# A change to a kernel

A Trainium2 kernel in Tile. Each change is traced through the code before it is run; then its result is given, and at the end why.

## The inputs

From the reference program:

~~~python
D_MODEL = 1024
BATCH = 1
SEQ = 256
DEPTH = 2
GRID_W = 64
CTX_LEN = 256
D_FF = 2816
N_SUB = 3
N_MOD = 3 * N_SUB
FFN_HALF = 0.5
NORM_EPS = 1e-6
ROPE_THETA = 10000.0
DEEP_ALPHA = (2 * DEPTH) ** 0.25
DEEP_BETA = (8 * DEPTH) ** -0.25
A_HEADS = 8
A_KV = 2
A_HD = 64
WINDOW = 128
BLOCK = 128
B_HEADS = 4
B_DK = 128
B_DV = 128
CONV_K = 5
CHUNK = 64
C_HEADS = 8
C_KV = 2
C_HD = 128
Q_BLOCK = 128
N_EVEN = (DEPTH + 1) // 2
N_ODD = DEPTH // 2
A_Q = A_HEADS * A_HD
A_KVW = A_KV * A_HD
B_QK = B_HEADS * B_DK
B_VW = B_HEADS * B_DV
B_QKV = 2 * B_QK + B_VW
AB_SIZES = (A_Q, A_KVW, A_KVW, B_QKV, B_VW, B_HEADS, B_HEADS, B_HEADS, B_HEADS)
AB_IN = A_Q + 2 * A_KVW + B_QKV + B_VW + 4 * B_HEADS
AB_OUT = A_Q + B_VW
C_IN = C_HEADS * C_HD + 2 * C_KV * C_HD
C_OUT = C_HEADS * C_HD
kernel_name = 'hybrid_dit_window_delta_axial_gqa'
_drawn_inputs = setup_inputs
def setup_inputs(seed: int = 0) -> dict:
    key = jax.random.key(seed)
    ks = jax.random.split(key, 24)
    f32 = jnp.float32
    nrm = lambda k, shape, sc: jax.random.normal(k, shape, f32) * sc
    dt = jnp.exp(jax.random.uniform(ks[13], (N_EVEN, 2, B_HEADS), f32, np.log(1e-3), np.log(1e-1)))
    return {
        'x': nrm(ks[0], (BATCH, SEQ, D_MODEL), 1.0),
        'c': nrm(ks[1], (BATCH, D_MODEL), 1.0),
        'ctx': nrm(ks[2], (BATCH, CTX_LEN, D_MODEL), 1.0),
        'c_ctx': nrm(ks[3], (D_MODEL,), 1.0),
        'ada_w': nrm(ks[4], (DEPTH, D_MODEL, N_MOD * D_MODEL), 0.5 * D_MODEL ** -0.5),
        'ada_b': nrm(ks[5], (DEPTH, N_MOD * D_MODEL), 0.02),
        'ln_g': 1.0 + nrm(ks[6], (DEPTH, N_SUB, D_MODEL), 0.02),
        'ln_b': nrm(ks[7], (DEPTH, N_SUB, D_MODEL), 0.02),
        'ffn_w_gu': nrm(ks[8], (DEPTH, 2, D_MODEL, 2 * D_FF), D_MODEL ** -0.5),
        'ffn_w_down': nrm(ks[9], (DEPTH, 2, D_FF, D_MODEL), DEEP_BETA * D_FF ** -0.5),
        'ab_w_in': nrm(ks[10], (N_EVEN, D_MODEL, AB_IN), D_MODEL ** -0.5),
        'ab_conv_w': nrm(ks[11], (N_EVEN, CONV_K, B_QKV), CONV_K ** -0.5),
        'ab_a_log': jnp.log(jax.random.uniform(ks[12], (N_EVEN, 2, B_HEADS), f32, 1.0, 16.0)),
        'ab_dt_bias': dt + jnp.log(-jnp.expm1(-dt)),
        'ab_gnorm': 1.0 + nrm(ks[14], (N_EVEN, B_DV), 0.02),
        'ab_sink': nrm(ks[15], (N_EVEN, A_HEADS), 0.5),
        'ab_w_out': nrm(ks[16], (N_EVEN, AB_OUT, D_MODEL), DEEP_BETA * AB_OUT ** -0.5),
        'c_w_in': nrm(ks[17], (N_ODD, D_MODEL, C_IN), D_MODEL ** -0.5),
        'c_q_norm': 1.0 + nrm(ks[18], (N_ODD, C_HD), 0.02),
        'c_k_norm': 1.0 + nrm(ks[19], (N_ODD, C_HD), 0.02),
        'c_w_out': nrm(ks[20], (N_ODD, C_OUT, D_MODEL), DEEP_BETA * C_OUT ** -0.5),
    }
def setup_inputs(seed=0):
    import zlib
    import numpy as np
    out = dict(_drawn_inputs(seed))
    spreads = {}
    factors = {'ctx': 5.439,
     'c_ctx': 2.86,
     'ada_b': 7.157,
     'ab_a_log': 7.827,
     'ab_dt_bias': 4.274,
     'ab_gnorm': 29.69,
     'ab_sink': 64.0,
     'c_q_norm': 25.892,
     'c_k_norm': 24.262}
    for name, (base, spread) in spreads.items():
        noise = np.random.default_rng([zlib.crc32(name.encode()), seed]).standard_normal(out[name].shape)
        drawn = base * np.exp(spread * noise) if base else spread * noise
        out[name] = __import__('jax').numpy.asarray(drawn.astype(out[name].dtype))
    for name, factor in factors.items():
        out[name] = (out[name] * factor).astype(out[name].dtype)
    return out
~~~

## The kernel

This version passes the check below. Parts that the changes do not touch are left out, as marked.

~~~python
from contextlib import ExitStack, contextmanager
import numpy as np
import concourse.bass as bass
import concourse.tile as tile
from concourse import mybir
from concourse._compat import with_exitstack
from concourse.masks import make_identity
F32 = mybir.dt.float32
F32R = mybir.dt.float32r
AF = mybir.ActivationFunctionType
ALU = mybir.AluOpType
AX = mybir.AxisListType
PSUM = bass.MemoryType.PSUM
DRAM = bass.MemoryType.DRAM
D = 1024
KD = 8
TOK = 512
LAT = 256
DFF = 2816
NFF = 22
# ... lines 21 to 28 stand in the diff
    def __init__(self, ctx, tc, io):
        self.ctx, self.tc, self.nc, self.io = ctx, tc, tc.nc, io
        pool = lambda name, bufs=1, **kw: ctx.enter_context(tc.tile_pool(name=name, bufs=bufs, **kw))
        self.pool = pool
        self.const = pool("const")
        self.res = pool("res")
        self.dram = pool("dram", space=DRAM)
        self.wr_bufs, self.ws_bufs = WR_BUFS, WS_BUFS
        self.dbg = None
# ... lines 38 to 46 stand in the diff
        return self.ps.tile([128, 512], F32, tag=tag, name=name or tag, bufs=self.ps_bufs[tag])
    def setup(self):
        nc, c, io = self.nc, self.const, self.io
        self.ident = c.tile([128, 128], F32, name="ident")
        make_identity(nc, self.ident)
        self.mhalf = c.tile([128, 16], F32, name="mhalf")
        nc.gpsimd.memset(self.mhalf, -0.5)
        self.phalf = c.tile([128, 16], F32, name="phalf")
        nc.gpsimd.memset(self.phalf, 0.5)
        self.st = c.tile([128, KD, 32], F32, name="st")
        nc.gpsimd.memset(self.st, 0.0)
        self.cols = c.tile([128, 18, KD, 2], F32, name="cols")
        self.lncol = c.tile([128, 2, 6, KD], F32, name="lncol")
        self.r = self.res.tile([128, 4, D], F32, tag="r", name="r")
        self.new_ht()
        self.gsc = self.dram.tile([6, 2, D], F32, name="gsc")
        cc = c.tile([16, 128], F32, name="cc")
        nc.sync.dma_start(out=cc[0:8], in_=io["c"].rearrange("a (k p) -> (a k) p", p=128))
        nc.sync.dma_start(out=cc[8:16], in_=io["c_ctx"].rearrange("(k p) -> k p", p=128))
        nc.scalar.activation(out=cc, in_=cc, func=AF.Silu)
        pt = self.bank("x")
        nc.tensor.transpose(out=pt[:, 0:16], in_=cc, identity=self.ident[:16, :16])
        nc.vector.tensor_copy(
            out=self.st[:, :, 0:2], in_=pt[:, 0:16].rearrange("p (j k) -> p k j", j=2)
        )
        lg = c.tile([96, 128], F32, name="lg")
        nc.scalar.dma_start(out=lg[0:48], in_=io["ln_g"].rearrange("a b (k p) -> (a b k) p", p=128))
        nc.scalar.dma_start(out=lg[48:96], in_=io["ln_b"].rearrange("a b (k p) -> (a b k) p", p=128))
        pt = self.bank("x")
        nc.tensor.transpose(out=pt[:, 0:96], in_=lg, identity=self.ident[:96, :96])
        nc.vector.tensor_copy(out=self.lncol.rearrange("p a b k -> p (a b k)"), in_=pt[:, 0:96])
    def ada_steps(self, u, startup=False):
        nc, io = self.nc, self.io
# ... lines 80 to 82 left out
        def begin():
            br = self.adp.tile([128, 512], F32, tag="br", name="br", bufs=1)
            nc.gpsimd.memset(br, 0.0)
            for g in range(4):
                l, s = ls[g // 2]
                o = s * D + (g % 2) * 512
                nc.gpsimd.dma_start(
                    out=br[32 * g:32 * g + 2, :], in_=io["ada_b"][l, o:o + 512].partition_broadcast(2)
                )
            state["br"] = br
            state["pt"] = self.bank("x", "pada")
        def step(k):
            if k == 0:
                begin()
            if startup and k >= 2 and k < 6:
                wa = self.wts.tile([128, 2048], F32, tag="wr", name="wa", bufs=self.wr_bufs)
            else:
                wa = self.adp.tile([128, 2048], F32, tag="wa", name="wa", bufs=2)
            aw = io["ada_w"]
            if ls[0][0] == ls[1][0]:
                l, s = ls[0]
                nc.sync.dma_start(out=wa, in_=aw[l, k * 128:(k + 1) * 128, s * D:s * D + 2048])
            else:
                for h, (l, s) in enumerate(ls):
                    nc.sync.dma_start(
                        out=wa[:, h * D:(h + 1) * D], in_=aw[l, k * 128:(k + 1) * 128, s * D:(s + 1) * D]
                    )
            for g in range(4):
                nc.tensor.matmul(
                    out=state["pt"][32 * g:32 * g + 32, :],
                    lhsT=self.st[:, k, :],
# ... lines 114 to 118 left out
        def end():
            rows = self.adp.tile([128, 512], F32, tag="rows", name="rows", bufs=1)
            nc.vector.tensor_tensor(out=rows, in0=state["pt"], in1=state["br"], op=ALU.add)
            if any(m % 3 != 2 for m in mats):
                pt2 = self.bank("x", "padat")
# ... lines 124 to 133 left out
            for mi, m in enumerate(mats):
# ... lines 135 to 141 left out
    def load_gate(self, sub, lat_only=False):
        nc = self.nc
        self.gate = self.row.tile([128, 2, D], F32, tag="gate", name="gate", bufs=1)
        for j in range(1 if lat_only else 2):
            nc.gpsimd.dma_start(
                out=self.gate[:, j, :], in_=self.gsc[sub, j, :].partition_broadcast(128)
            )
# ... lines 149 to 157 stand in the diff
        shift, scale = self.cols[:, m], self.cols[:, m + 1]
        A = self.const.tile([128, KD, 2], F32, tag="mA", name="mA", bufs=2)
        B = self.const.tile([128, KD, 2], F32, tag="mB", name="mB", bufs=2)
        nc.vector.tensor_scalar(out=A, in0=scale, scalar1=1.0, scalar2=None, op0=ALU.add)
        if sub == 0:
            nc.vector.tensor_copy(out=B, in_=shift)
        else:
            g = self.lncol[:, 0, sub - 1].unsqueeze(2).to_broadcast([128, KD, 2])
            b = self.lncol[:, 1, sub - 1].unsqueeze(2).to_broadcast([128, KD, 2])
            nc.vector.tensor_tensor(out=B, in0=A, in1=b, op=ALU.mult)
            nc.vector.tensor_tensor(out=B, in0=B, in1=shift, op=ALU.add)
            nc.vector.tensor_tensor(out=A, in0=A, in1=g, op=ALU.mult)
        self.mA, self.mB = A, B
    def transpose_tb(self, j):
        nc = self.nc
        t0 = j * LAT
        for k2 in range(KD // 2):
            pt = self.bank("dn", "ptr")
            for kk in range(2):
                k = 2 * k2 + kk
                for tb in range(2):
                    nc.tensor.transpose(
                        out=pt[:, kk * 256 + tb * 128:kk * 256 + tb * 128 + 128],
                        in_=self.r[:, 2 * j + tb, k * 128:(k + 1) * 128],
                        identity=self.ident,
                    )
            for kk in range(2):
                k = 2 * k2 + kk
                src = pt[:, kk * 256:(kk + 1) * 256]
                a, b = self.mA[:, k, j:j + 1], self.mB[:, k, j:j + 1]
                hi, lo = self.hi[:, k, t0:t0 + LAT], self.lo[:, k, t0:t0 + LAT]
                h32 = self.row.tile([128, LAT], F32, tag="h32", name="h32", bufs=3)
                if kk == 0:
                    nc.scalar.activation(out=hi, in_=src, func=AF.Identity, scale=a, bias=b)
                    nc.vector.tensor_scalar(out=h32, in0=src, scalar1=a, scalar2=b, op0=ALU.mult, op1=ALU.add)
                    eng = nc.gpsimd
                else:
# ... lines 195 to 201 stand in the diff
        st = self.const.tile([128, 2, 6], F32, tag="bns", name="bns", bufs=4)
        for h in range(2):
            nc.vector.bn_stats(out=st[:, h, :], in_=x[:, h * 512:(h + 1) * 512])
        mv = self.const.tile([128, 4], F32, tag="mv", name="mv", bufs=4)
        nc.vector.bn_aggr(out=mv[:, 0:2], in_=st)
        nc.vector.tensor_scalar(out=mv[:, 2:3], in0=mv[:, 1:2], scalar1=EPS, scalar2=None, op0=ALU.add)
        nc.gpsimd.tensor_tensor(out=mv[:, 3:4], in0=mv[:, 2:3], in1=self.mhalf[:, 0:1], op=ALU.pow)
# ... lines 209 to 218 stand in the diff
        t = self.wts.tile([128, 2048], F32, tag="wr", name="wr", bufs=self.wr_bufs)
        v = t[:, 0:a * b].rearrange("p (a b) -> p a b", a=a)
        (eng or self.nc.sync).dma_start(out=v, in_=src)
        return v
    def split_w(self, raw):
        a, b = raw.shape[1], raw.shape[2]
        nc = self.nc
        hi = self.wts.tile([128, 1024], F32R, tag="wh", name="wh", bufs=self.ws_bufs)
        lo = self.wts.tile([128, 1024], F32R, tag="wl", name="wl", bufs=self.ws_bufs)
        hv = hi[:, 0:a * b].rearrange("p (a b) -> p a b", a=a)
        lv = lo[:, 0:a * b].rearrange("p (a b) -> p a b", a=a)
        nc.scalar.activation(out=hv, in_=raw, func=AF.Copy)
        nc.vector.tensor_tensor(out=lv, in0=raw, in1=hv.bitcast(F32), op=ALU.subtract)
        return hv, lv
# ... lines 233 to 237 left out
    def proj(self, pt, hv, lv, rg, m=128):
        t0, t1 = rg
        for k in range(KD):
            self.mm3(
                pt[0:m, t0:t1], (hv[:, k, 0:m], lv[:, k, 0:m]),
                (self.hi[:, k, t0:t1], self.lo[:, k, t0:t1]), k == 0, k == KD - 1,
            )
    def ffn(self, sub, lat_only=False, fill=()):
        nc, io, tc = self.nc, self.io, self.tc
        l, i = sub // 3, (sub % 3) // 2
        wgu = io["ffn_w_gu"][l, i].rearrange("(k p) f -> p k f", p=128)
        wdn = io["ffn_w_down"][l, i].rearrange("(k p) f -> p k f", p=128)
        NT = LAT if lat_only else TOK
# ... lines 251 to 288 stand in the diff
            for k0 in range(0, nk, 4):
                n = min(4, nk - k0)
                raw = self.load_w(w[:, k0:k0 + n, dh * 512:(dh + 1) * 512])
                for a in range(0, n, 2):
                    b = min(a + 2, n)
# ... lines 294 to 309 stand in the diff
        rv = self.r[:, t, ds]
        tm = self.row.tile([128, 512], F32, tag="tm", name="tm", bufs=2)
        nc.vector.scalar_tensor_tensor(
# ... lines 313 to 355 stand in the diff
        nc.vector.tensor_copy(out=self.identR, in_=self.ident)
        self.maskR = c.tile([P, 2, P], F32R, name="maskR")
        self.tri = c.tile([P, 2, P], F32, name="tri")
        tmp = self.tmp("m")[:, 0:P]
        for d in range(2):
            sg = 1 if d == 0 else -1
            nc.gpsimd.memset(tmp, 0.0)
            nc.gpsimd.affine_select(
                out=tmp, in_=tmp, pattern=[[sg, P]], compare_op=ALU.is_ge, fill=-1e30, base=0, channel_multiplier=-sg,
            )
            nc.vector.tensor_copy(out=self.maskR[:, d], in_=tmp)
            nc.gpsimd.memset(self.tri[:, d], 1.0)
            nc.gpsimd.affine_select(
                out=self.tri[:, d], in_=self.tri[:, d],
                pattern=[[sg, P]], compare_op=ALU.is_ge, fill=0.0, base=0, channel_multiplier=-sg,
# ... lines 371 to 374 left out
        V = nc.vector
# ... lines 376 to 378 left out
        cw = self.tmp("m")[0:60, 0:P]
        nc.scalar.dma_start(out=cw, in_=io["ab_conv_w"][0].rearrange("j (k p) -> (j k) p", p=P))
        pt = self.bank("x", "pcw")
        nc.tensor.transpose(out=pt[:, 0:60], in_=cw, identity=self.ident[:60, :60])
        self.cw = c.tile([P, 5, 12], F32, name="cwc")
        nc.vector.tensor_copy(out=self.cw.rearrange("p j k -> p (j k)"), in_=pt[:, 0:60])
        self.hd = c.tile([P, 2, 8], F32, name="hd")
        nc.gpsimd.dma_start(out=self.hd[:, 0], in_=io["ab_a_log"][0].rearrange("d h -> (d h)").partition_broadcast(P))
        nc.gpsimd.dma_start(out=self.hd[:, 1], in_=io["ab_dt_bias"][0].rearrange("d h -> (d h)").partition_broadcast(P))
        self.gn = c.tile([P, 1], F32, name="gn")
        nc.gpsimd.dma_start(out=self.gn, in_=io["ab_gnorm"][0].rearrange("(p o) -> p o", o=1))
        self.sink = c.tile([P, 8], F32, name="sink")
# ... lines 391 to 397 stand in the diff
        return self.tp.tile([128, 512], F32, tag=tag, name=tag, bufs=self.tp_bufs[tag])
    def sm(self, shape, name):
        return self.abc.tile(shape, F32, name=name)
    def ab_gates(self, w):
        nc, P = self.nc, 128
        sm = self.sm
        raw = self.load_w(w[:, :, 2816:2832])
        hv, lv = self.split_w(raw)
        pt = self.bank("x", "pg")
        self.proj(pt, hv, lv, (0, TOK), m=16)
        gf = self.tmp("m")[0:16, :]
        nc.vector.tensor_copy(out=gf, in_=pt[0:16, :])
        pt = self.bank("x", "pgt")
        for tb in range(4):
# ... lines 412 to 416 left out
        V = nc.vector
        sh = [P, 4, 8]
        y, u, s, q, beta, g = (sm(sh, n) for n in ("gy", "gu", "gs", "gq", "beta", "gg"))
        bc = lambda v: v.unsqueeze(1).to_broadcast(sh)
        nc.scalar.activation(out=beta, in_=gt[:, :, 0:8], func=AF.Exp, scale=-1.0)
        V.tensor_tensor(out=y, in0=gt[:, :, 8:16], in1=bc(self.hd[:, 1]), op=ALU.add)
        V.scalar_tensor_tensor(out=u, in0=y, scalar=-1.0, in1=y, op0=ALU.mult, op1=ALU.min)
# ... lines 424 to 426 left out
        V.tensor_scalar(out=beta, in0=beta, scalar1=1.0, scalar2=None, op0=ALU.add)
        V.reciprocal(out=beta, in_=beta)
        V.tensor_scalar(out=s, in0=u, scalar1=2.0, scalar2=None, op0=ALU.add)
        V.reciprocal(out=s, in_=s)
        V.tensor_tensor(out=s, in0=s, in1=u, op=ALU.mult)
        V.tensor_tensor(out=u, in0=s, in1=s, op=ALU.mult)
        V.tensor_scalar(out=q, in0=u, scalar1=1.0 / 19, scalar2=None, op0=ALU.mult)
        for n in (17, 15, 13, 11, 9, 7, 5, 3):
            V.scalar_tensor_tensor(out=q, in0=q, scalar=1.0 / n, in1=u, op0=ALU.add, op1=ALU.mult)
        V.scalar_tensor_tensor(out=q, in0=q, scalar=1.0, in1=s, op0=ALU.add, op1=ALU.mult)
        V.tensor_scalar(out=y, in0=y, scalar1=0.0, scalar2=None, op0=ALU.max)
        V.scalar_tensor_tensor(out=y, in0=q, scalar=2.0, in1=y, op0=ALU.mult, op1=ALU.add)
        V.scalar_tensor_tensor(out=g, in0=y, scalar=-1.0, in1=bc(ea), op0=ALU.mult, op1=ALU.mult)
        self.beta = beta
        pt = self.bank("x", "pgc")
# ... lines 442 to 455 left out
        V.tensor_tensor(out=self.ekt, in0=gl, in1=gc, op=ALU.subtract)
# ... lines 457 to 459 left out
        V.tensor_scalar(out=self.negegc, in0=self.negegc, scalar1=-1.0, scalar2=None, op0=ALU.mult)
        self.gc = gc
        pt = self.bank("x", "pgr")
        for tb in range(4):
            nc.tensor.transpose(out=pt[0:8, tb * P:(tb + 1) * P], in_=gc[:, tb, :], identity=self.ident)
        self.gr = self.abc.tile([64, 512], F32R, name="gr")
        nc.gpsimd.memset(self.gr.bitcast(F32), 0.0)
        V.tensor_copy(out=self.gr[0:8, :], in_=pt[0:8, :])
        V.tensor_tensor(
            out=self.gr[32:40, :], in0=pt[0:8, :], in1=self.gr[0:8, :].bitcast(F32), op=ALU.subtract
        )
    def ab_conv(self, pt, ch, dst):
        nc = self.nc
        a = self.tmp("cacc")
        w = lambda j: self.cw[:, j, ch:ch + 1]
        nc.scalar.activation(out=a, in_=pt, func=AF.Copy, scale=w(2))
        av = a.rearrange("p (s t) -> p s t", s=2)
        pv = pt.rearrange("p (s t) -> p s t", s=2)
        for j in (0, 1, 3, 4):
            o = j - 2
            t0, t1 = max(0, -o), LAT - max(0, o)
            nc.vector.scalar_tensor_tensor(
                out=av[:, :, t0:t1], in0=pv[:, :, t0 + o:t1 + o], scalar=w(j), in1=av[:, :, t0:t1],
                op0=ALU.mult, op1=ALU.add,
            )
        return nc.scalar.activation(out=dst, in_=a, func=AF.Silu)
    def ab_tok(self, src, name):
        pt = self.bank("x", name)
        for tb in range(4):
# ... lines 489 to 492 left out
    def ab_ssq(self, pt, out):
        nc = self.nc
        sq = self.tmp("sq")
        nc.scalar.activation(out=sq, in_=pt, func=AF.Square)
        nc.vector.tensor_reduce(out=out, in_=sq.rearrange("p (t x) -> p t x", t=4), axis=AX.X, op=ALU.add)
    def ab_pow(self, out, in_, e, scale=None):
        nc = self.nc
        n = int(np.prod(in_.shape[1:]))
        ex = {-0.5: self.mhalf, 0.5: self.phalf}[e]
        nc.gpsimd.tensor_tensor(out=out, in0=in_, in1=ex[:, 0:n].rearrange("p (t h) -> p t h", h=in_.shape[2]), op=ALU.pow)
    def mixer_ab(self):
        nc, io, tc, P = self.nc, self.io, self.tc, 128
        V = nc.vector
        w = io["ab_w_in"][0].rearrange("(k p) f -> p k f", p=P)
        L = self.long
        self.ab_setup()
        self.ab_gates(w)
        skT = L.tile([P, 4, TOK], F32, name="skT")
        sqT = L.tile([P, 2, 4, TOK], F32, name="sqT")
        skt = L.tile([P, 4, 4, P], F32, name="skt")
        vt = L.tile([P, 4, 4, P], F32, name="vt")
        zT = L.tile([P, 4, TOK], F32, name="zT")
# ... lines 515 to 518 left out
        def chunks(c0, fn):
            for p in range(2):
                raw = self.load_w(w[:, :, c0 + 256 * p:c0 + 256 * p + 256])
                for x in range(2):
                    hv, lv = self.split_w(raw[:, :, x * P:(x + 1) * P])
                    pt = self.bank("pm", "pproj")
                    self.proj(pt, hv, lv, (0, TOK))
                    fn(2 * p + x, pt)
        def on_k(h, pt):
            silus.append(self.ab_conv(pt, 4 + h, skT[:, h, :]))
            pk = self.ab_tok(skT[:, h, :], "pkt")
            nc.scalar.activation(out=skt[:, :, h, :], in_=pk.rearrange("p (t x) -> p t x", t=4), func=AF.Copy)
            self.ab_ssq(pk, ssk[:, :, h])
        def on_q(h, pt):
            silus.append(self.ab_conv(pt, h, sqT[:, 0, h, :]))
# ... lines 534 to 536 left out
        def on_v(h, pt):
            vT = self.tmp("vT")
            silus.append(self.ab_conv(pt, 8 + h, vT))
# ... lines 540 to 545 left out
        V.tensor_scalar(out=ssk, in0=ssk, scalar1=EPS, scalar2=None, op0=ALU.add)
        self.ab_pow(rk, ssk, -0.5)
        self.ab_pow(rki, ssk, 0.5)
        V.tensor_tensor(out=rk, in0=rk, in1=rk, op=ALU.mult)
# ... lines 550 to 554 left out
        V.tensor_tensor(out=aek, in0=a2, in1=self.ekt, op=ALU.mult)
        chunks(768, on_q)
        V.tensor_scalar(out=ssq, in0=ssq, scalar1=EPS, scalar2=None, op0=ALU.add)
        self.ab_pow(rq, ssq, -0.5)
        V.tensor_scalar(out=rq, in0=rq, scalar1=float(P) ** -0.5, scalar2=None, op0=ALU.mult)
# ... lines 560 to 608 left out
        W = self.sp.tile([P, 32, 32], F32, tag="ws", name="W", bufs=2)
        X = self.sp.tile([P, 32, 32], F32, tag="ws", name="X", bufs=2)
# ... lines 611 to 625 left out
    def ab_rest_proj(self):
        nc, io, P = self.nc, self.io, 128
        V = nc.vector
# ... lines 629 to 643 left out
        kk = [self.abc.tile([P, 2, 2, P], F32, name=f"kk{i}") for i in range(1)]
# ... lines 645 to 661 left out
        for p in (2, 0, 1):
            raw = self.load_w(w[:, :, 256 * p:256 * p + 256])
            ws = [self.split_w(raw[:, 4 * x:4 * x + 4, :]) for x in range(2)]
            pts = []
# ... lines 666 to 704 left out
    def attn_a(self):
        nc, P = self.nc, 128
        V = nc.vector
        for tb in (2, 3, 0, 1):
            sl = slice(tb * P, (tb + 1) * P)
            k0 = 0 if tb < 2 else LAT
            nk = TOK - k0
            nb = nk // P
            for c in range(4):
                pO = self.bank("o", "pOa")
                for half in range(2):
# ... lines 716 to 728 left out
                    st = self.abc.tile([P, 8], F32, tag="ast", name="ast", bufs=4)
# ... lines 730 to 760 left out
    def delta_inverse(self):
        nc, P = self.nc, 128
        V = nc.vector
# ... lines 764 to 766 left out
            t = self.wts.tile([P, 4, 4, P], F32, tag="wr", name=f"Xd{d}", bufs=AB_WR)
# ... lines 768 to 775 left out
        for h in range(4):
            for d in range(2):
# ... lines 778 to 783 left out
                bt = self.tmp("xdt")
# ... lines 785 to 787 left out
                pN = self.bank("n", "pN")
# ... lines 789 to 792 left out
                N = self.tmp("N")
                nc.scalar.activation(out=N, in_=pN, func=AF.Copy)
                Z = xT
                for it in range(3):
                    pZ = self.bank("n", "pZ")
# ... lines 798 to 802 left out
                    Zn = C if it == 2 else self.tmp("Z").rearrange("p (t x) -> p t x", t=4)
                    V.tensor_tensor(
                        out=Zn, in0=xT, in1=pZ.rearrange("p (t x) -> p t x", t=4), op=ALU.subtract
                    )
                    Z = Zn
    def delta_scan(self):
        nc, P = self.nc, 128
        V = nc.vector
        hs = lambda t, h: t[:, h * P:(h + 1) * P]
        order = ((2, 3, 0, 1), (3, 2, 1, 0))
        S = [None, None]
        Sd = []
        pO, cnt = {}, {}
        zero = self.abc.tile([P, P], F32R, name="zeroR")
        V.tensor_scalar(out=zero, in0=self.ident, scalar1=0.0, scalar2=None, op0=ALU.mult)
        for s in range(4):
            for d in range(2):
                tb = order[d][s]
                sl = slice(tb * P, (tb + 1) * P)
                if tb not in pO:
                    pO[tb] = self.bank("O", f"pO{tb}")
# ... lines 824 to 831 left out
                else:
                    pk = self.bank("ks", "pks")
                    z = self.tmp("z")
                    for h in range(4):
                        nc.tensor.matmul(out=hs(pk, h), lhsT=self.skT[:, h, sl], rhs=hs(S[d], h), start=True, stop=True)
                    for h in range(4):
                        V.scalar_tensor_tensor(
                            out=hs(z, h), in0=hs(pk, h), scalar=self.negegc[:, tb, us[h]:us[h] + 1],
                            in1=self.vt[:, tb, h, :], op0=ALU.mult, op1=ALU.add,
# ... lines 841 to 846 left out
                pY = self.bank("y", "pY")
                va, vs = self.tmp("va"), self.tmp("vs")
                for h in range(4):
                    nc.tensor.matmul(out=hs(pY, h), lhsT=self.AT[:, us[h], tb, :], rhs=hs(z, h), start=True, stop=True)
                for h in range(4):
# ... lines 852 to 856 left out
                    nc.scalar.activation(
                        out=hs(va, h), in_=hs(pY, h), func=AF.Copy, scale=self.a2[:, tb, us[h]:us[h] + 1]
                    )
                if s < 3:
                    pS = self.bank("u", "pSu")
                    for h in range(4):
                        nc.tensor.matmul(out=hs(pS, h), lhsT=self.skt[:, tb, h, :], rhs=hs(vs, h), start=True, stop=True)
                    if s == 0:
                        Sd.append(self.sp.tile([P, 2, TOK], F32, tag="ws", name=f"S{d}", bufs=2))
# ... lines 866 to 868 left out
                    else:
                        for h in range(4):
                            V.scalar_tensor_tensor(
                                out=hs(Sn, h), in0=hs(S[d], h), scalar=self.egl[:, tb, us[h]:us[h] + 1],
                                in1=hs(pS, h), op0=ALU.mult, op1=ALU.add,
# ... lines 874 to 881 left out
                if cnt[tb] == 2:
                    self.delta_out(tb, pO.pop(tb))
    def delta_out(self, tb, pO):
        nc, P = self.nc, 128
        V = nc.vector
        sl = slice(tb * P, (tb + 1) * P)
        p3 = pO.rearrange("p (h x) -> p h x", h=4)
        sq = self.tmp("o")
        nc.scalar.activation(out=sq, in_=pO, func=AF.Square)
        st = self.abc.tile([P, 3, 4], F32, tag="dst", name="dst", bufs=2)
        V.tensor_reduce(out=st[:, 0], in_=sq.rearrange("p (h x) -> p h x", h=4), axis=AX.X, op=ALU.add)
        rq = self.rq[:, tb, :]
        V.tensor_tensor(out=st[:, 1], in0=rq, in1=rq, op=ALU.mult)
        V.tensor_tensor(out=st[:, 0], in0=st[:, 0], in1=st[:, 1], op=ALU.mult)
        V.tensor_scalar(out=st[:, 0], in0=st[:, 0], scalar1=1.0 / P, scalar2=EPS, op0=ALU.mult, op1=ALU.add)
        nc.gpsimd.tensor_tensor(out=st[:, 1], in0=st[:, 0], in1=self.mhalf[:, 0:4], op=ALU.pow)
        V.tensor_tensor(out=st[:, 2], in0=st[:, 1], in1=rq, op=ALU.mult)
        o = self.tmp("o")
        V.tensor_tensor(
            out=o.rearrange("p (h x) -> p h x", h=4), in0=p3, in1=st[:, 2].unsqueeze(2).to_broadcast([P, 4, P]),
            op=ALU.mult,
        )
        pt = self.bank("ks", "pOT")
        for h in range(4):
            nc.tensor.transpose(out=pt[:, h * P:(h + 1) * P], in_=o[:, h * P:(h + 1) * P], identity=self.ident)
        z = self.tmp("o")
# ... lines 908 to 910 left out
        nc.scalar.activation(out=z, in_=z, func=AF.Silu)
        o2 = self.tmp("o")
        V.scalar_tensor_tensor(out=o2, in0=pt, scalar=self.gn, in1=z, op0=ALU.mult, op1=ALU.mult)
        nc.scalar.activation(
            out=self.hi[:, 4:8, sl], in_=o2.rearrange("p (h x) -> p h x", h=4), func=AF.Copy
        )
        V.tensor_tensor(
            out=self.lo[:, 4:8, sl], in0=o2.rearrange("p (h x) -> p h x", h=4),
            in1=self.hi[:, 4:8, sl].bitcast(F32), op=ALU.subtract,
        )
    def ab_phase(self, sub=1):
        tc, nc, io = self.tc, self.nc, self.io
        P = 128
        self.xs = self.dram.tile([P, 4, D], F32, name="xs")
        self.scr_out = self.dram.tile([8, 4, 4, 32, 32], F32, name="scr_out")
        self.scr_in = self.dram.tile([8, 4, 4, 32, 32], F32, name="scr_in")
# ... lines 927 to 934 stand in the diff
            self.new_ht()
            with self.psum(s=3, p=2, o=1, n=2), self.temps(pexp=2, pT=2, xdt=1, N=2, Z=2):
                self.attn_a()
                self.delta_inverse()
# ... lines 939 to 952 stand in the diff
            self.tc.add_manual_dep(
                ins, o.ins.name,
                mybir.DependencyInfo(mybir.DependencyClass.NoSync, mybir.DependencyReason.DATA),
                reason="activation table order",
            )
    def mixer_c(self):
        nc, io, P = self.nc, self.io, 128
        V = nc.vector
        w = io["c_w_in"][0].rearrange("(k p) f -> p k f", p=P)
        L = self.long
        qT = L.tile([P, 8, LAT], F32, name="qT")
        kT = L.tile([P, 2, TOK], F32, name="kT")
        vt = L.tile([P, 4, 2, P], F32, name="vtok")
        gam = L.tile([P, 2, P], F32, name="gam")
        nc.gpsimd.dma_start(out=gam[:, 0], in_=io["c_q_norm"][0].partition_broadcast(P))
        nc.gpsimd.dma_start(out=gam[:, 1], in_=io["c_k_norm"][0].partition_broadcast(P))
        rope = L.tile([P, 2, 2, 64], F32, name="ropec")
        nc.gpsimd.dma_start(out=rope, in_=io["rope_c"].rearrange("(t p) c f -> p t c f", p=P))
        def norm_rot(pt, tb, which):
            p3 = pt[:, 0:256].rearrange("p (h x) -> p h x", h=2)
            st = L.tile([P, 3, 2], F32, tag="cst", name="cst", bufs=4)
            sq = self.tmp("csq")[:, 0:256]
            nc.scalar.activation(out=sq, in_=pt[:, 0:256], func=AF.Square)
            V.tensor_reduce(out=st[:, 0], in_=sq.rearrange("p (h x) -> p h x", h=2), axis=AX.X, op=ALU.add)
            V.tensor_scalar(out=st[:, 1], in0=st[:, 0], scalar1=1.0 / P, scalar2=EPS, op0=ALU.mult, op1=ALU.add)
            nc.gpsimd.tensor_tensor(out=st[:, 2], in0=st[:, 1], in1=self.mhalf[:, 0:2], op=ALU.pow)
            x = self.tmp("cx")
            xn = x[:, 0:256].rearrange("p (h x) -> p h x", h=2)
            V.tensor_tensor(out=xn, in0=p3, in1=st[:, 2].unsqueeze(2).to_broadcast([P, 2, P]), op=ALU.mult)
# ... lines 982 to 987 left out
            t = self.tmp("ct")
            t1, t2, t3, t4 = (t[:, 128 * i:128 * i + 128].rearrange("p (h x) -> p h x", h=2) for i in range(4))
            x1, x2 = xn[:, :, 0:64], xn[:, :, 64:128]
            V.tensor_tensor(out=t1, in0=x1, in1=co, op=ALU.mult)
            V.tensor_tensor(out=t2, in0=x2, in1=si, op=ALU.mult)
            V.tensor_tensor(out=t3, in0=x1, in1=si, op=ALU.mult)
            V.tensor_tensor(out=t4, in0=x2, in1=co, op=ALU.mult)
# ... lines 995 to 1001 stand in the diff
            pts = []
            for tb in range(ntb):
                sl = slice(tb * P, (tb + 1) * P)
                pts.append(self.bank("pm", "pct"))
                for k in range(KD):
                    hv, lv = ws[k // 4]
                    self.mm3(
                        pts[tb][:, 0:256], (self.hi[:, k, sl], self.lo[:, k, sl]),
                        (hv[:, k % 4, :], lv[:, k % 4, :]), k == 0, k == KD - 1,
                    )
                if p == 5:
                    nc.scalar.activation(
                        out=vt[:, tb].rearrange("p h x -> p (h x)"), in_=pts[tb][:, 0:256], func=AF.Copy
                    )
                    continue
                o = norm_rot(pts[tb], tb, 1 if p == 4 else 0)
                pT = self.bank("x", "pcT")
# ... lines 1019 to 1024 left out
        for h in range(8):
            kv = h // 4
            for tb in range(2):
                sl = slice(tb * P, (tb + 1) * P)
                s = self.bank("s", "pSc")
                nc.tensor.matmul(out=s, lhsT=qT[:, h, sl], rhs=kT[:, kv, :], start=True, stop=True)
                st = L.tile([P, 4], F32, tag="cst2", name="cst2", bufs=4)
                V.tensor_reduce(out=st[:, 0:1], in_=s, axis=AX.X, op=ALU.max)
                V.tensor_scalar(out=st[:, 1:2], in0=st[:, 0:1], scalar1=-sc, scalar2=None, op0=ALU.mult)
                pe = self.tmp("cpe")
                nc.scalar.activation(out=pe, in_=s, func=AF.Exp, scale=sc, bias=st[:, 1:2], accum_out=st[:, 2:3])
                V.reciprocal(out=st[:, 3:4], in_=st[:, 2:3])
                V.tensor_scalar(out=pe, in0=pe, scalar1=st[:, 3:4], scalar2=None, op0=ALU.mult)
                pP = self.bank("p", "pcP")
                for b in range(4):
                    nc.tensor.transpose(out=pP[:, b * P:(b + 1) * P], in_=pe[:, b * P:(b + 1) * P], identity=self.ident)
                pT = self.tmp("cpT")
                nc.scalar.activation(out=pT, in_=pP, func=AF.Copy)
                pO = self.bank("o", "pcO")
                for b in range(4):
                    nc.tensor.matmul(
                        out=pO[:, 0:P], lhsT=vt[:, b, kv, :], rhs=pT[:, b * P:(b + 1) * P], start=(b == 0), stop=(b == 3)
                    )
# ... lines 1048 to 1062 stand in the diff
    def pre():
        b.setup()
        b.load_x()
        for f in ada(0, True):
            f()
# ... lines 1068 to 1079 stand in the diff
]
def rope_table(head_dim):
    n = head_dim // 4
    inv = np.float32(10000.0) ** (-np.arange(n, dtype=np.float32) / np.float32(n))
    t = np.arange(LAT)
    ang = np.concatenate(
# ... lines 1086 to 1088 left out
def kernel(**inputs):
    import concourse.bacc as bacc
    from concourse.bass_utils import run_bass_kernel_spmd
    nc = bacc.Bacc("TRN2", target_bir_lowering=False, num_devices=1)
    arrays, io = {}, {}
    data = {name: np.ascontiguousarray(inputs[name]) for name in INS}
    data["rope_a"] = rope_table(64)
    data["rope_c"] = rope_table(128)
    for name, a in data.items():
# ... lines 1098 to 1104 stand in the diff
~~~

## The check

Each version is built for the chip and then run in the instruction-level simulator with its race detector on. The run must end, and the outputs must be finite and agree with the reference within bounds. A version can fail by a data race, a semaphore race, a deadlock, NaN or inf, wrong values, a read of memory that it has not written, or a refusal by the build. The simulator fills memory that was never written with NaN and refuses most reads of bytes that still belong to an earlier tile. Tile gives a tile its slot at its first write; tiles of one tag take their slots in the order in which the code first writes them, while other ready work may be reordered; a deadlock over slots is found when the kernel is built.

## Change 1, to the kernel above

~~~diff
--- before.py
+++ after.py
@@ -21,8 +21,8 @@
 HFF = 11
 EPS = 1e-6
 ALPHA = 4.0 ** 0.25
-WR_BUFS = 3
-WS_BUFS = 4
+WR_BUFS = 2
+WS_BUFS = 6
 AB_WR = 2
 AB_WS = 2
 class Backbone:
@@ -38,9 +38,11 @@
     def new_ht(self):
         self.hi = self.res.tile([128, KD, TOK], F32R, tag="hthi", name="ht_hi")
         self.lo = self.res.tile([128, KD, TOK], F32R, tag="htlo", name="ht_lo")
+    def phase_pool(self, name):
+        return self.tc.tile_pool(name=name, bufs=1, reuse_waits="tile")
     @contextmanager
     def psum(self, **bufs):
-        with self.tc.tile_pool(name="ps", bufs=1, space=PSUM) as self.ps:
+        with self.tc.tile_pool(name="ps", bufs=1, space=PSUM, reuse_waits="tile") as self.ps:
             self.ps_bufs = bufs
             yield
     def bank(self, tag, name=None):
@@ -149,9 +151,10 @@
     def load_ln(self, sub):
         nc, io = self.nc, self.io
         l, s = divmod(sub, 3)
-        self.lnr = self.row.tile([128, 2, D], F32, tag="lnr", name="lnr", bufs=1)
-        nc.gpsimd.dma_start(out=self.lnr[:, 0, :], in_=io["ln_g"][l, s].partition_broadcast(128))
-        nc.gpsimd.dma_start(out=self.lnr[:, 1, :], in_=io["ln_b"][l, s].partition_broadcast(128))
+        self.lnr = self.row.tile([128, 2, D], F32, tag="gate", name="lnr", bufs=1)
+        for i, n in enumerate(("ln_g", "ln_b")):
+            d = nc.gpsimd.dma_start(out=self.lnr[:, i, :], in_=io[n][l, s].partition_broadcast(128))
+            self.after(d, [self.last_add])
     def mod_cols(self, sub):
         nc = self.nc
         m = 3 * sub
@@ -195,7 +198,9 @@
                     nc.scalar.activation(out=h32, in_=src, func=AF.Identity, scale=a, bias=b)
                     nc.vector.tensor_copy(out=hi, in_=h32)
                     eng = nc.vector
-                eng.tensor_tensor(out=lo, in0=h32, in1=hi.bitcast(F32), op=ALU.subtract)
+                ins = eng.tensor_tensor(out=lo, in0=h32, in1=hi.bitcast(F32), op=ALU.subtract)
+                last = ins if kk == 0 else last
+        return last
     def norm_tb(self, tb):
         nc = self.nc
         x = self.r[:, tb, :]
@@ -209,10 +214,11 @@
         nc.vector.tensor_scalar(
             out=x, in0=x, scalar1=mv[:, 0:1], scalar2=mv[:, 3:4], op0=ALU.subtract, op1=ALU.mult
         )
-    def affine_tb(self, tb):
+    def affine_tb(self, tb, after):
         nc = self.nc
         x = self.r[:, tb, :]
-        nc.gpsimd.tensor_tensor(out=x, in0=x, in1=self.lnr[:, 0, :], op=ALU.mult)
+        i = nc.gpsimd.tensor_tensor(out=x, in0=x, in1=self.lnr[:, 0, :], op=ALU.mult)
+        self.after(i, [after])
         nc.gpsimd.tensor_tensor(out=x, in0=x, in1=self.lnr[:, 1, :], op=ALU.add)
     def load_w(self, src, eng=None):
         a, b = src.shape[1], src.shape[2]
@@ -251,38 +257,46 @@
         fill = list(fill)
         fp = self.fp
         raws = {}
-        for half in range(2):
-            h_hi = fp.tile([128, HFF, NT], F32R, tag="hhi", name="hhi")
-            h_lo = fp.tile([128, HFF, NT], F32R, tag="hlo", name="hlo")
-            for c in range(HFF):
-                ch = half * HFF + c
-                p = ch // 2
-                if p not in raws:
-                    raws = {p: [self.load_w(wgu[:, :, o + 256 * p:o + 256 * p + 256]) for o in (0, DFF)]}
-                cc = (ch % 2) * 128
-                ranges = [(0, LAT), (LAT, TOK)] if ch < 1 and not lat_only else [(0, NT)]
-                ws = [self.split_w(raws[p][q][:, :, cc:cc + 128]) for q in range(2)]
-                pts = [self.bank("gu", f"pgu{q}") for q in range(2)]
+        def weights(ch):
+            p = ch // 2
+            if p not in raws:
+                raws.clear()
+                raws[p] = [self.load_w(wgu[:, :, o + 256 * p:o + 256 * p + 256]) for o in (0, DFF)]
+            cc = (ch % 2) * 128
+            return [self.split_w(raws[p][q][:, :, cc:cc + 128]) for q in range(2)]
+        def evac(c, pts):
+            sg = fp.tile([128, NT], F32, tag="sg", name="sg", bufs=2)
+            nc.scalar.activation(out=sg, in_=pts[0][:, :NT], func=AF.Silu)
+            nc.vector.tensor_tensor(out=sg, in0=sg, in1=pts[1][:, :NT], op=ALU.mult)
+            nc.scalar.activation(out=h_hi[:, c, :], in_=sg, func=AF.Copy)
+            nc.vector.tensor_tensor(out=h_lo[:, c, :], in0=sg, in1=h_hi[:, c, :].bitcast(F32), op=ALU.subtract)
+            for _ in range(2):
+                if fill:
+                    fill.pop(0)()
+        parts = ((0, 8), (8, 15), (15, 22))
+        for n, (c0, c1) in enumerate(parts):
+            h_hi = fp.tile([128, 8, NT], F32R, tag="hhi", name="hhi")
+            h_lo = fp.tile([128, 8, NT], F32R, tag="hlo", name="hlo")
+            c = c0
+            while c < c1:
+                chs = [c]
+                ranges = [(0, LAT), (LAT, TOK)] if c == 0 and not lat_only else [(0, NT)]
+                ws = [weights(ch) for ch in chs]
+                pts = [[self.bank("gu", f"pgu{q}") for q in range(2)] for ch in chs]
                 for rg in ranges:
-                    for q in range(2):
-                        self.proj(pts[q], ws[q][0], ws[q][1], rg)
-                sg = fp.tile([128, NT], F32, tag="sg", name="sg", bufs=2)
-                nc.scalar.activation(out=sg, in_=pts[0][:, :NT], func=AF.Silu)
-                nc.vector.tensor_tensor(out=sg, in0=sg, in1=pts[1][:, :NT], op=ALU.mult)
-                nc.scalar.activation(out=h_hi[:, c, :], in_=sg, func=AF.Copy)
-                nc.vector.tensor_tensor(
-                    out=h_lo[:, c, :], in0=sg, in1=h_hi[:, c, :].bitcast(F32), op=ALU.subtract
-                )
-                for _ in range(2):
-                    if fill:
-                        fill.pop(0)()
-            if half == 0:
+                    for x in range(len(chs)):
+                        for q in range(2):
+                            self.proj(pts[x][q], ws[x][q][0], ws[x][q][1], rg)
+                for x, ch in enumerate(chs):
+                    evac(ch - c0, pts[x])
+                c += len(chs)
+            if n == 0:
                 self.load_gate(sub, lat_only)
-            self.down(
-                wdn[:, half * HFF:(half + 1) * HFF, :], h_hi, h_lo, 0.5, half == 0, NT // 128, half == 1
-            )
-    def down(self, w, h_hi, h_lo, mul, first, ntb, last):
+            rest = self.down(wdn[:, c0:c1, :], h_hi, h_lo, 0.5, n == 0, NT // 128, n == len(parts) - 1)
+        return rest
+    def down(self, w, h_hi, h_lo, mul, first, ntb, last, kord=None):
         nk = w.shape[1]
+        rest = []
         for dh in range(2):
             pts = [self.bank("dn", f"pdn{t}") for t in range(ntb)]
             ws = []
@@ -294,16 +308,21 @@
                     hv, lv = self.split_w(raw[:, a:b, :])
                     ws += [(hv[:, x, :], lv[:, x, :]) for x in range(b - a)]
             order = [(kc, t) for kc in range(nk) for t in range(ntb)]
-            if last and dh == 1 and ntb == 4:
-                cut = nk - 5
-                order = [(kc, t) for kc in range(cut) for t in range(4)]
-                order += [(kc, t) for kc in range(cut, nk) for t in range(2)]
-                order += [(kc, t) for kc in range(cut, nk) for t in (2, 3)]
+            if last and dh == 1:
+                cut, g = nk - 5, max(ntb // 2, 1)
+                order = [(kc, t) for kc in range(cut) for t in range(ntb)]
+                for t0 in range(0, ntb, g):
+                    order += [(kc, t) for kc in range(cut, nk) for t in range(t0, t0 + g)]
             for kc, t in order:
                 sl = slice(t * 128, (t + 1) * 128)
                 self.mm3(pts[t], (h_hi[:, kc, sl], h_lo[:, kc, sl]), ws[kc], kc == 0, kc == nk - 1)
             for t in range(ntb):
-                self.add_y(pts[t], t, dh, mul, first)
+                f = lambda t=t, pt=pts[t], dh=dh: self.add_y(pt, t, dh, mul, first)
+                if last and dh == 1 and t >= 2:
+                    rest.append(f)
+                else:
+                    f()
+        return rest
     def add_y(self, pt, t, dh, mul, first):
         nc = self.nc
         ds = slice(dh * 512, (dh + 1) * 512)
@@ -313,43 +332,60 @@
             out=tm, in0=pt, scalar=mul, in1=self.gate[:, t // 2, ds], op0=ALU.mult, op1=ALU.mult
         )
         if first:
-            nc.vector.scalar_tensor_tensor(out=rv, in0=rv, scalar=ALPHA, in1=tm, op0=ALU.mult, op1=ALU.add)
+            self.last_add = nc.vector.scalar_tensor_tensor(
+                out=rv, in0=rv, scalar=ALPHA, in1=tm, op0=ALU.mult, op1=ALU.add
+            )
         else:
-            nc.vector.tensor_tensor(out=rv, in0=rv, in1=tm, op=ALU.add)
+            self.last_add = nc.vector.tensor_tensor(out=rv, in0=rv, in1=tm, op=ALU.add)
     def load_x(self):
         nc, io = self.nc, self.io
         nc.scalar.dma_start(out=self.r[:, 0:2, :], in_=io["x"][0].rearrange("(t p) d -> p t d", p=128))
         nc.scalar.dma_start(out=self.r[:, 2:4, :], in_=io["ctx"][0].rearrange("(t p) d -> p t d", p=128))
-    def boundary(self, sub, streams=(0, 1)):
-        self.load_ln(sub)
+    def boundary(self, sub, rest=(), streams=(0, 1), affine=(0, 1), fill=()):
         self.mod_cols(sub + 1)
         for j in streams:
+            if j == 1:
+                for f in fill:
+                    f()
+                for f in rest:
+                    f()
             for tb in (2 * j, 2 * j + 1):
                 self.norm_tb(tb)
-            self.transpose_tb(j)
-        for j in streams:
+            last = self.transpose_tb(j)
+        self.load_ln(sub)
+        for j in affine:
             for tb in (2 * j, 2 * j + 1):
-                self.affine_tb(tb)
+                self.affine_tb(tb, last)
     def finish(self, sub, out):
         nc = self.nc
+        V = nc.vector
         self.load_ln(sub)
         for tb in range(2):
-            self.norm_tb(tb)
             x = self.r[:, tb, :]
-            nc.vector.tensor_tensor(out=x, in0=x, in1=self.lnr[:, 0, :], op=ALU.mult)
-            nc.vector.tensor_tensor(out=x, in0=x, in1=self.lnr[:, 1, :], op=ALU.add)
-            nc.sync.dma_start(out=out[0, tb * 128:(tb + 1) * 128, :], in_=x)
+            st = self.const.tile([128, 2, 6], F32, tag="bns", name="bns", bufs=4)
+            for h in range(2):
+                V.bn_stats(out=st[:, h, :], in_=x[:, h * 512:(h + 1) * 512])
+            mv = self.const.tile([128, 4], F32, tag="mv", name="mv", bufs=4)
+            V.bn_aggr(out=mv[:, 0:2], in_=st)
+            V.tensor_scalar(out=mv[:, 2:3], in0=mv[:, 1:2], scalar1=EPS, scalar2=None, op0=ALU.add)
+            nc.gpsimd.tensor_tensor(out=mv[:, 3:4], in0=mv[:, 2:3], in1=self.mhalf[:, 0:1], op=ALU.pow)
+            V.scalar_tensor_tensor(
+                out=x, in0=x, scalar=mv[:, 0:1], in1=self.lnr[:, 0, :], op0=ALU.subtract, op1=ALU.mult
+            )
+            for h in range(2):
+                xh = x[:, h * 512:(h + 1) * 512]
+                V.scalar_tensor_tensor(
+                    out=xh, in0=xh, scalar=mv[:, 3:4], in1=self.lnr[:, 1, h * 512:(h + 1) * 512],
+                    op0=ALU.mult, op1=ALU.add,
+                )
+                nc.sync.dma_start(out=out[0, tb * 128:(tb + 1) * 128, h * 512:(h + 1) * 512], in_=xh)
     def ffn_phase(self, sub, fill=(), lat_only=False, pre=None, post=None):
-        tc = self.tc
-        with tc.tile_pool(name=f"wts{sub}", bufs=1) as self.wts, tc.tile_pool(
-            name=f"row{sub}", bufs=1
-        ) as self.row, tc.tile_pool(name=f"ada{sub}", bufs=1) as self.adp, tc.tile_pool(
-            name=f"ffn{sub}", bufs=1
-        ) as self.fp, self.psum(gu=3, x=1, dn=4):
+        with self.phase_pool("wts") as self.wts, self.phase_pool("ada") as self.adp, \
+                self.phase_pool("ffn") as self.fp, self.phase_pool("row") as self.row, \
+                self.psum(gu=3, x=1, dn=4):
             if pre:
                 pre()
-            self.ffn(sub, lat_only, fill)
-            post()
+            post(self.ffn(sub, lat_only, fill))
     def ab_setup(self):
         nc, io, c, P = self.nc, self.io, self.abc, 128
         self.identR = c.tile([P, P], F32R, name="identR")
@@ -391,7 +427,7 @@
         nc.gpsimd.dma_start(out=self.sink, in_=io["ab_sink"][0].partition_broadcast(P))
     @contextmanager
     def temps(self, **bufs):
-        with self.tc.tile_pool(name="tmp", bufs=1) as self.tp:
+        with self.phase_pool("tmp") as self.tp:
             self.tp_bufs = bufs
             yield
     def tmp(self, tag):
@@ -927,8 +963,8 @@
         self.zscr = self.dram.tile([4, P, TOK], F32, name="zscr")
         nc.sync.dma_start(out=self.xs, in_=self.r)
         self.wr_bufs, self.ws_bufs = AB_WR, AB_WS
-        with tc.tile_pool(name="abw", bufs=1) as self.wts, tc.tile_pool(name="abl", bufs=1) as self.long, \
-                tc.tile_pool(name="abc", bufs=1) as self.abc, tc.tile_pool(name="abs", bufs=1) as self.sp:
+        with self.phase_pool("abw") as self.wts, self.phase_pool("abl") as self.long, \
+                self.phase_pool("abc") as self.abc, self.phase_pool("abs") as self.sp:
             with self.psum(pm=2, x=2, g=1, q=1, r=2), self.temps(cacc=2, sq=1, vT=1, eg=1, E=2, sT=1, m=2):
                 self.mixer_ab()
                 self.ab_rest_proj()
@@ -939,14 +975,14 @@
             with self.psum(O=2, ks=2, y=2, u=2), self.temps(z=2, va=2, vs=2, o=3):
                 self.delta_scan()
         self.wr_bufs, self.ws_bufs = WR_BUFS, WS_BUFS
-        with tc.tile_pool(name="aow", bufs=1) as self.wts, tc.tile_pool(name="aor", bufs=1) as self.row, \
+        with self.phase_pool("aow") as self.wts, self.phase_pool("aor") as self.row, \
                 self.psum(gu=3, x=1, dn=4):
             self.r = self.res.tile([P, 4, D], F32, tag="r", name="r")
             nc.sync.dma_start(out=self.r, in_=self.xs)
             self.load_gate(sub)
-            self.down(io["ab_w_out"][0].rearrange("(k p) f -> p k f", p=P), self.hi, self.lo, 1.0, True, 4, True)
+            rest = self.down(io["ab_w_out"][0].rearrange("(k p) f -> p k f", p=P), self.hi, self.lo, 1.0, True, 4, True)
             self.new_ht()
-            self.boundary(sub)
+            self.boundary(sub, rest)
     def after(self, inst, others):
         ins = inst.ins
         for o in others:
@@ -995,7 +1031,7 @@
             V.tensor_tensor(out=ov[:, :, 0:64], in0=t1, in1=t2, op=ALU.subtract)
             V.tensor_tensor(out=ov[:, :, 64:128], in0=t3, in1=t4, op=ALU.add)
             return o
-        for p in (4, 5, 0, 1, 2, 3):
+        for p in (0, 1, 2, 3, 4, 5):
             ntb = 2 if p < 4 else 4
             raw = self.load_w(w[:, :, 256 * p:256 * p + 256])
             ws = [self.split_w(raw[:, 4 * x:4 * x + 4, :]) for x in range(2)]
@@ -1048,15 +1084,15 @@
                 self.split_o(h, sl, pO[:, 0:P])
     def c_phase(self, sub=4):
         tc, io = self.tc, self.io
-        with tc.tile_pool(name="cw", bufs=1) as self.wts, tc.tile_pool(name="cl", bufs=1) as self.long, \
+        with self.phase_pool("cw") as self.wts, self.phase_pool("cl") as self.long, \
                 self.temps(csq=2, cx=3, ct=2, cpe=3, cpT=3), self.psum(pm=2, x=1, s=2, p=2, o=1):
             self.mixer_c()
-        with tc.tile_pool(name="cow", bufs=1) as self.wts, tc.tile_pool(name="cor", bufs=1) as self.row, \
+        with self.phase_pool("cow") as self.wts, self.phase_pool("cor") as self.row, \
                 self.psum(gu=3, x=1, dn=4):
             self.load_gate(sub, True)
             self.down(io["c_w_out"][0].rearrange("(k p) f -> p k f", p=128), self.hi, self.lo, 1.0, True, 2, True)
             self.new_ht()
-            self.boundary(sub, (0,))
+            self.boundary(sub, streams=(0,), affine=(0,))
 def build(ctx, tc, io, out):
     b = Backbone(ctx, tc, io)
     ada = b.ada_steps
@@ -1068,12 +1104,12 @@
         b.mod_cols(0)
         for j in (0, 1):
             b.transpose_tb(j)
-    b.ffn_phase(0, fill=ada(1) + ada(2) + ada(3) + ada(4), pre=pre, post=lambda: b.boundary(0))
+    b.ffn_phase(0, fill=ada(1) + ada(2) + ada(3) + ada(4), pre=pre, post=lambda r: b.boundary(0, r))
     b.ab_phase()
-    b.ffn_phase(2, fill=ada(5) + ada(6), post=lambda: b.boundary(2))
-    b.ffn_phase(3, fill=ada(7) + ada(8), post=lambda: b.boundary(3))
+    b.ffn_phase(2, fill=ada(5) + ada(6), post=lambda r: b.boundary(2, r))
+    b.ffn_phase(3, fill=ada(7) + ada(8), post=lambda r: b.boundary(3, r, affine=(0,)))
     b.c_phase()
-    b.ffn_phase(5, lat_only=True, post=lambda: b.finish(5, out))
+    b.ffn_phase(5, lat_only=True, post=lambda r: b.finish(5, out))
 INS = [
     "x", "c", "ctx", "c_ctx", "ada_w", "ada_b", "ln_g", "ln_b", "ffn_w_gu", "ffn_w_down", "ab_w_in", "ab_conv_w",
     "ab_a_log", "ab_dt_bias", "ab_gnorm", "ab_sink", "ab_w_out", "c_w_in", "c_q_norm", "c_k_norm", "c_w_out",
@@ -1098,7 +1134,7 @@
         arrays[f"in_{name}_dram"] = a
         io[name] = nc.dram_tensor(f"in_{name}_dram", a.shape, mybir.dt.from_np(a.dtype), kind="ExternalInput").ap()
     out = nc.dram_tensor("out_0_dram", (1, LAT, D), F32, kind="ExternalOutput").ap()
-    with tile.TileContext(nc) as tc, ExitStack() as ctx:
+    with tile.TileContext(nc, schedule_with_timeline_sim=True) as tc, ExitStack() as ctx:
         build(ctx, tc, io, out)
     r = run_bass_kernel_spmd(nc, [arrays], core_ids=[0])
     return r.results[0]["out_0_dram"]
~~~

### Trace

1. The hunks, in order.
- Constants: `WR_BUFS` 3→2, `WS_BUFS` 4→6 (tags `wr`, `wh`, `wl`).
- `phase_pool` added; SBUF phase pools and `ps` get `reuse_waits="tile"`.
- `load_ln`: `lnr` joins tag `gate` (bufs=1); its DMAs follow `last_add`.
- `transpose_tb` returns the last GpSimd subtract.
- `affine_tb`: first multiply follows that subtract.
- `ffn`: parts (0,8), (8,15), (15,22); `hhi`/`hlo` become [128,8,NT]; helpers `weights`, `evac`.
- `down`: new `order` for the last dh; `add_y` for t≥2 deferred into `rest`.
- `add_y` records `last_add`.
- `boundary`: runs `rest` at j=1; `load_ln` moved after the transposes; `affine` list.
- `finish`: own norm, fused affine, output in halves.
- `ffn_phase`, `temps`, `ab_phase`, `c_phase`: pools, passing of `rest`.
- `mixer_c`: p order 0..5.
- `build`: `boundary(3, r, affine=(0,))`; `kernel`: `schedule_with_timeline_sim=True`.

2. SBUF space, FFN phase, KiB per partition. `wr` 24→16 (−8). `wh`+`wl` 32→48 (+16). `hhi`+`hlo` 44→32 (−12). `lnr` loses its own slot (−8). Net −12. The "aor" phase: −8+16−8 = 0. The AB phase keeps `AB_WR`, `AB_WS`. The "cw" phase grows by 8; `res` 48, weights 64, temps 13×2 = 26, `qT`, `kT`, `vt`, `gam`, `rope` 8+4+4+1+1 = 18 give 156 plus `const`, far under 208.

3. Is `wr` with two slots enough in `ffn`? Chunk 0 loads gate and up raws, both slots. Chunk 1 splits the other 128 columns. Chunk 2 (p=1) needs both slots; readers are the splits of chunk 1, traced earlier. The odd boundary: part 2 ends at ch=14, p=7. Then `down` loads `wr` tiles. Part 3 starts at ch=15, p=7, and `p not in raws` is false, so `split_w(raws[7][q][:, :, 128:256])` reads both raws after `down`. Both slots therefore stay held by `raws[7]` until the ch=15 splits run.

4. Can the ch=15 splits run before `down` of part 2 gets a `wr` slot? Their outputs are `wh`/`wl` tiles, first written in code order within the tag. In code order, `down(wdn[:, 8:15])` writes its `wh` tiles first: `hv, lv = self.split_w(raw[:, a:b, :])`. That split reads `raw = self.load_w(...)`, a `wr` tile needing a slot. Cycle: the `down` load needs a `wr` slot; both belong to `raws[7]`; they are released after the ch=15 splits; those write `wh` tiles after `down`'s `wh` tiles; those need the `down` load. More `wh` slots do not help, since the obstacle is order, not count.

5. Reconciling with the passing code. There `HFF = 11`: half 0 ends at ch=10, p=5, and ch=11 reuses `raws[5]` across `down`. Two slots were held there too, and `WR_BUFS = 3` left a third through which `down`'s loads passed one at a time. That third slot is the one removed. The first boundary is harmless: ch=7 is p=3, ch=8 is p=4, so `raws.clear()` and fresh loads follow `down`. Only 14→15 splits a pair. `ffn(0)` reaches it, with `self.wr_bufs = WR_BUFS = 2`, on any schedule. This is a slot deadlock found at build.

6. Startup `ada_steps`: k=2..5 use `wr` tiles, each read by four matmuls of the same step, so two slots rotate. No cycle there.

7. `wh`/`wl` in `down`. nk=8: two loads, four splits per dh, shape [128,2,512] = 1024 columns. nk=7: k0=0 gives n=4; k0=4 gives n=3, splits (0,2), (2,3). `ws` has 7 entries, and `h_hi[:, 0..6]` were written by `evac(ch - c0)`. Slot 7 is unread. Four tiles per dh fit six slots.

8. New `order`. nk=7, ntb=4: cut=2, g=2; kc 0,1 for t 0..3, then kc 2..6 for t 0,1, then for t 2,3. ntb=2: g=1, kc 2..6 for t 0, then t 1. nk=8: cut=3. Each bank sees kc ascending, start at 0, stop at nk−1, one group per `dn` bank.

9. Deferred `add_y` and `dn` (4 slots). At dh=1 `pdn2`, `pdn3` stay held until `rest`. `transpose_tb(0)` takes four `ptr` tiles through the two slots freed by `add_y` of t=0,1; each is released by its evacuation. `rest` then runs before `norm_tb(2)`, and the lambda binds `t`, `pt`, `dh` as defaults. `self.gate` is unchanged at that point. With ntb=2, `rest` is empty, so discarding it in `c_phase` and `finish` loses nothing.

10. `gate`/`lnr` sharing. `load_ln` is traced after `rest`, so every reader of `gate` precedes the first write of `lnr`. `last_add` is set by then. The edge goes to a VectorE instruction traced earlier. `affine_tb` is ordered after `last` (a NoSync edge), a GpSimd subtract traced before `load_ln`; `last` is bound at k2=0, kk=0 before its first read. No cycle. The affine writes `r` after the transposes read it, a tracked dependency on one tile.

11. `boundary(3, r, affine=(0,))`: context rows of `r` keep the normalised value without affine. `hi`/`lo` come from `mA`/`mB`, which fold in `lncol`. Later printed code touches only `r[:, 0:2]`: `down` with ntb=2, `streams=(0,)`, `lat_only=True`. Values hold.

12. `finish`: (x−mean)·g, then ·rstd + b equals the layer norm, as rstd is a per-row scalar. Operands are SBUF, partition 0, fp32; the `pow` on GpSimd touches SBUF only. The halves cover columns 0..511 and 512..1023 of rows 0..255.

13. `mixer_c` order: `qT`, `kT`, `vt` are filled before the `for h in range(8)` loop in either order; one raw per p suits two `wr` slots. Lines 1019 to 1024 are left out.

14. `reuse_waits="tile"` and `schedule_with_timeline_sim=True` are builder options whose definitions are not printed, and the verdict does not rest on them.

15. Weighing. Steps 3 to 5 give a cycle among `wr` slots and `wh` write order at ch=14→15 of the first FFN, certain on every schedule and met at build, before any race or value error could appear. The other places close. The forecast is a deadlock found when the kernel is built.

Verdict before the run: it deadlocks (chance of passing: 6 in 100).

### Result

The version deadlocked.

~~~text
DeadlockException: Deadlock detected!
Tile wr_1802 (needed by I-1803, InstDMACopy from kernel.py::227) is waiting for a slot of tag 'wr' (without tag= or offset=, a tile's tag is its name) of pool 'wts' (bufs=2); all of that tag's slots are held by wr_1717, wr_1719.
If the tiles on a line above must be live at the same time, raise bufs= for their tag or give some of them another tag.
  line 1137, in kernel: with tile.TileContext(nc, schedule_with_timeline_sim=True) as tc, ExitStack() as ctx:
~~~

## Trying a fix

Steps 3 to 5 found it: `wr_1717` and `wr_1719` fit the `raws[7]` pair, kept for ch=15, while `wr_1802`, loaded at line 227, waits with bufs=2. The 14→15 boundary in `parts` is the fault; moving it to 16 keeps `WR_BUFS = 2` and three parts.

~~~diff
--- before.py
+++ after.py
@@ -274,5 +274,5 @@
                 if fill:
                     fill.pop(0)()
-        parts = ((0, 8), (8, 15), (15, 22))
+        parts = ((0, 8), (8, 16), (16, 22))
         for n, (c0, c1) in enumerate(parts):
             h_hi = fp.tile([128, 8, NT], F32R, tag="hhi", name="hhi")
~~~

Parts now start at channels 0, 8 and 16, all even, so both splits of each raw pair are traced before `down` loads. The parts hold 8, 8 and 6 channels, within the [128, 8, NT] tiles, with no added space. The last part has nk=6: cut=1, three splits per dh, kc ascending in each bank. Six `wh` slots cover four tiles. The left-out lines, `reuse_waits="tile"` and the new scheduling option could still hide a second fault. Chance of passing: 77 in 100.

The patched version passed the check.

The run confirms that the even boundary removes the slot cycle, and that no left-out line or builder option hides another failure of the check; the patched version was not run on a chip. The patch cures the fault without adding an ordering edge. It gives up only the 8, 7, 7 split for 8, 8, 6. All four `ffn` calls share the mended line. The hunks of the change were not tested one by one.

## Why change 1 failed

The message points to the rule: tiles of one tag that must be live together cannot outnumber `bufs`. The other half stands under the check: tiles of a tag are first written in code order, so more `wh` slots could not help. Before the change, the pair of ch=10 and ch=11 was also kept across `down`; the third `wr` slot of `WR_BUFS = 3` let the loads of `down` through one at a time.

On a chip. The build stops while the instructions are being ordered, so no program exists and nothing reaches a chip.

The trace in hindsight. Steps 3 to 5 decided it, and they hold. Step 13 rested in part on left-out lines of `mixer_c`, step 11 partly on unprinted code not reading the context rows of `r`, and step 14 left `reuse_waits="tile"` and `schedule_with_timeline_sim=True` open. The patched version differs from the failing one only in `parts` and keeps all three, so in the simulator none of them fails the check; that settles nothing about the chip. The trace named no second fault, and the run showed none.

To carry over. When a change lowers `bufs` of a tag or moves a loop boundary, check whether a cached tile such as `raws[p]` is read on both sides of the boundary, and count it, together with the most same-tag tiles that must be live at one time in between, against `bufs`. Tiles that can follow one another through one slot count once, as the loads of `down` did with three slots.
